# A change to a kernel

A Trainium2 kernel in raw Bass for eight cores. Each change is traced through the code before it is run; then its result is given, and at the end why.

## The inputs

From the reference program:

~~~python
D_MODEL = 2048
BATCH = 4
SEQ = 2048
DEPTH = 2
DEC_BATCH = 32
DEC_SEQ = 1
PAST_LEN = 16384
PAGE_SIZE = 128
N_HEADS = 16
KV_HEADS = 4
HEAD_DIM = 64
GROUP = N_HEADS // KV_HEADS
ATTN_W = N_HEADS * HEAD_DIM
KV_W = KV_HEADS * HEAD_DIM
WINDOW = 128
ATTN_SCALE = HEAD_DIM ** -0.5
NEG_INF = -1e30
N_BUCKETS = 32
MAX_DISTANCE = 128
CONV_W = D_MODEL // 4
CONV_K = 3
POOL_W = D_MODEL // 4
POOL_WINDOWS = (2, 4, 8, 16)
N_POOL_GROUPS = 4
POOL_GROUP = POOL_W // N_POOL_GROUPS
POOL_PREV = 15
IN_W = ATTN_W + 2 * KV_W + 3 * CONV_W + POOL_W
D_FF = 5632
DEEPNORM_ALPHA = (2 * DEPTH) ** 0.25
DEEPNORM_BETA = (8 * DEPTH) ** -0.25
LN_EPS = 1e-5
kernel_name = "hymba_swa_conv_pool_deepnorm_step"
def setup_inputs(seed: int = 0) -> dict:
    key = jax.random.key(seed)
    ks = jax.random.split(key, 24)
    nrm = lambda kk, shape, s=1.0: jax.random.normal(kk, shape, jnp.float32) * s
    wc = min(WINDOW, PAST_LEN)
    return {
        'x_prompt': nrm(ks[0], (BATCH, SEQ, D_MODEL)),
        'x_sample': nrm(ks[1], (DEC_BATCH, DEC_SEQ, D_MODEL)),
        'cache_k': nrm(ks[2], (DEPTH, DEC_BATCH, wc, KV_HEADS, HEAD_DIM)),
        'cache_v': nrm(ks[3], (DEPTH, DEC_BATCH, wc, KV_HEADS, HEAD_DIM)),
        'state_conv': nrm(ks[4], (DEPTH, DEC_BATCH, CONV_K - 1, CONV_W)),
        'state_pool': nrm(ks[5], (DEPTH, DEC_BATCH, POOL_PREV, POOL_W)),
        'state_ffn': nrm(ks[6], (DEPTH, DEC_BATCH, CONV_K - 1, 2 * D_FF)),
        'rel_table': nrm(ks[7], (N_BUCKETS, N_HEADS), 0.5),
        'w_in': nrm(ks[8], (DEPTH, D_MODEL, IN_W), D_MODEL ** -0.5),
        'conv_w': nrm(ks[9], (DEPTH, CONV_K, CONV_W), CONV_K ** -0.5),
        'pool_w': nrm(ks[10], (DEPTH, N_POOL_GROUPS, POOL_GROUP, POOL_GROUP), POOL_GROUP ** -0.5),
        'pool_scale': 1.0 + nrm(ks[11], (DEPTH, POOL_W), 0.1),
        'sinks': nrm(ks[12], (DEPTH, N_HEADS), 0.5),
        'w_o': nrm(ks[13], (DEPTH, D_MODEL, D_MODEL), D_MODEL ** -0.5 * DEEPNORM_BETA),
        'ln1_g': 1.0 + nrm(ks[14], (DEPTH, D_MODEL), 0.02),
        'ln1_b': nrm(ks[15], (DEPTH, D_MODEL), 0.02),
        'w_up': nrm(ks[16], (DEPTH, D_MODEL, 2 * D_FF), D_MODEL ** -0.5),
        'ffn_conv_w': nrm(ks[17], (DEPTH, CONV_K, 2 * D_FF), CONV_K ** -0.5),
        'w_down': nrm(ks[18], (DEPTH, D_FF, D_MODEL), D_FF ** -0.5 * DEEPNORM_BETA),
        'ln2_g': 1.0 + nrm(ks[19], (DEPTH, D_MODEL), 0.02),
        'ln2_b': nrm(ks[20], (DEPTH, D_MODEL), 0.02),
    }
~~~

## The kernel

This version passes the check below. Parts that the changes do not touch are left out, as marked.

~~~python
import contextlib
import math
import numpy as np
import concourse.bass as bass
import concourse.mybir as mybir
from concourse.bass_utils import run_bass_kernel_spmd
F32 = mybir.dt.float32
BF16 = mybir.dt.bfloat16
ALU = mybir.AluOpType
AF = mybir.ActivationFunctionType
AX = mybir.AxisListType
D = 2048
NCH = 16
SEQ = 2048
H = 260
NM = 1024
NP = H + NM
NS = 4
NT = NP + NS
INW = 3584
DFF = 5632
NPAIR = DFF // 128
NFT = 2 * NPAIR
WIN = 128
ALPHA = 4.0 ** 0.25
SCALE = 64 ** -0.5
EPS = 1e-5
NEG = -1e30
ATTNW = 1024
JBS = [12, 12, 12, 8]
SLOTS = [list(range(0, 12)), [12, 13, 14, 15, 0, 1, 2, 3, 4, 5, 6, 7],
         [8, 9, 10, 11, 0, 1, 2, 3, 4, 5, 6, 7], [12, 13, 14, 15, 8, 9, 10, 11]]
GRP = [[(128, 512), (512, 896), (896, NT)], [(256, 512), (512, 896), (896, NT)]]
XGR = [(0, 512), (512, 896), (896, NT)]
XLD = [(128, 512), (512, 896), (896, NT), (0, 128)]
XW = NT - 128
NSLOT = 4
class _Ins:
    __slots__ = ("eng", "fn", "deps", "dma", "sig", "val", "semi", "pos", "fsz")
    def __init__(self, eng, fn, dma):
        self.eng = eng
        self.fn = fn
        self.deps = set()
        self.dma = dma
        self.sig = False
        self.val = 0
        self.semi = -1
        self.pos = 0
        self.fsz = 0
class _Rec:
    def __getattr__(self, name):
        return lambda *a, **k: (name, a, k)
_REC = _Rec()
class Prog:
    ENGS = ("pe", "act", "dve", "pool", "sp")
    NDMA = 8
    def __init__(self, nc):
        self.nc = nc
        self.ins = []
        self.lastw = {}
        self.readers = {}
        self.dma_n = {e: 0 for e in self.ENGS}
        self.dma_hist = {e: [] for e in self.ENGS}
        self.npos = {e: 0 for e in self.ENGS}
    def add(self, eng, fn, reads=(), writes=(), dma=False):
        idx = len(self.ins)
        ins = _Ins(eng, fn(_REC), dma)
        psr = [r for r in reads if isinstance(r, tuple) and r[0] == "ps"]
        if psr:
            writes = list(writes) + psr
        for r in reads:
            w = self.lastw.get(r)
            if w is not None:
                ins.deps.add(w)
        for r in writes:
            w = self.lastw.get(r)
            if w is not None:
                ins.deps.add(w)
            rl = self.readers.get(r)
            if rl:
                ins.deps.update(rl)
        for r in reads:
            self.readers.setdefault(r, []).append(idx)
        for r in writes:
            self.lastw[r] = idx
            self.readers[r] = []
        if dma:
            n = self.dma_n[eng]
            self.dma_n[eng] = n + 1
            ins.semi = n % self.NDMA
            ins.val = 16 * (n // self.NDMA + 1)
            hist = self.dma_hist[eng]
            if n >= self.NDMA:
                ins.deps.add(hist[n - self.NDMA])
            hist.append(idx)
        ins.deps.discard(idx)
        ins.pos = self.npos[eng]
        self.npos[eng] += 1
        try:
            o_ = ins.fn[2].get("out")
            ins.fsz = o_.free_size() if o_ is not None else ins.fn[1][0].free_size()
        except Exception:
            ins.fsz = 0
        self.ins.append(ins)
        return idx
    def pe(self, fn, reads=(), writes=()):
        return self.add("pe", fn, reads, writes)
    def act(self, fn, reads=(), writes=()):
        return self.add("act", fn, reads, writes)
    def dve(self, fn, reads=(), writes=()):
        return self.add("dve", fn, reads, writes)
    def dma(self, eng, fn, reads=(), writes=()):
        return self.add(eng, fn, reads, writes, dma=True)
    def emit(self, final_eng="sp"):
# ... lines 115 to 125 left out
        def self_hazard(ins, p):
            if ins.eng not in ("dve", "act", "pool") or p.dma or p.eng != ins.eng:
                return False
            return True
# ... lines 130 to 143 left out
        with contextlib.ExitStack() as st:
            esem = {e: st.enter_context(nc.semaphore(f"es_{e}")) for e in self.ENGS}
            dsem = {
                e: [st.enter_context(nc.semaphore(f"ds_{e}{i}")) for i in range(self.NDMA)]
# ... lines 148 to 151 left out
            def run(engname, engobj):
                waited = {}
                for ins in per_eng[engname]:
# ... lines 155 to 165 left out
                    for key, v in need.items():
                        if waited.get(key, 0) >= v:
                            continue
                        sem = dsem[key[1]][key[2]] if key[0] == "d" else esem[key[1]]
# ... lines 170 to 198 left out
class Slabs:
    def __init__(self, P, tiles):
        self.P, self.tiles = P, tiles
        self.plan = []
        self.loaded = 0
        self.used = 0
        self.released = 0
    def load_next(self):
# ... lines 207 to 212 left out
        for h, (ap, nk) in enumerate(parts):
            self.P.dma("pool", lambda e, t=t, ap=ap, h=h, nk=nk: e.dma_start(out=t[:, h * 2048:h * 2048 + nk * nc_], in_=ap),
                       writes=[("slab", i % NSLOT, h)])
    def get(self, key):
        i = self.used
        assert self.plan[i][0] == key, (self.plan[i][0], key)
        assert i < self.loaded
        self.used += 1
        _, parts, nc_ = self.plan[i]
        t = self.tiles[i % NSLOT]
        half = parts[0][1]
        def lhs(k, m):
            o = (k // half) * 2048 + (k % half) * nc_ + m * 128
            return t[:, o:o + 128], ("slab", i % NSLOT, k // half)
        def full(k):
            o = (k // half) * 2048 + (k % half) * nc_
            return t[:, o:o + nc_], ("slab", i % NSLOT, k // half)
        lhs.full = full
        return lhs
    def release(self):
        self.released += 1
        if self.loaded < self.released + NSLOT:
            self.load_next()
def build():
    nc = bass.Bass("TRN2", target_bir_lowering=False)
    def din(name, shape, dt=F32):
        return nc.dram_tensor(name, list(shape), dt, kind="ExternalInput").ap()
    def dout(name, shape):
        return nc.dram_tensor(name, list(shape), F32, kind="ExternalOutput").ap()
# ... lines 242 to 244 left out
    ck = din("ck", [2, NS, 128, 256])
    cv = din("cv", [2, NS, 128, 256])
# ... lines 247 to 249 left out
    s_ffn = din("s_ffn", [2, 128, NFT, 8])
    s_ffn1 = din("s_ffn1", [2, NS * 2 * DFF])
# ... lines 252 to 271 left out
    vpo = dout("vpo", [2, 136, 256])
    kso = dout("kso", [2, NS, 127, 256])
    vso = dout("vso", [2, NS, 127, 256])
    convT = dout("convT", [2, 128, 4, 10])
    poolT = dout("poolT", [2, 128, 4, 75])
    ffnT = dout("ffnT", [2, 4, 128, 24, 6])
    ffno = dout("ffno", [2, NS * 2 * DFF])
    spill = nc.dram_tensor("spill", [128, NCH, XW], F32, kind="Internal").ap()
    st = contextlib.ExitStack()
    with st:
        def sb(name, shape, dt=F32):
            return st.enter_context(nc.sbuf_tensor(name, list(shape), dt))
        xT_t = sb("xT", [128, NCH, XW])
        X_t = sb("X", [128, NCH, NT], BF16)
        H_t = sb("H16", [128, 16, XW], BF16)
        slab_t = [sb(f"slab{i}", [128, 4096], BF16) for i in range(NSLOT)]
        SCW = 420
        NSCR = 6
        scr = [sb(f"scr{i}", [128, SCW]) for i in range(NSCR)]
        s1_t = sb("s1", [128, 392])
        rstd_t = sb("rstd", [128, 392])
        ident_f = sb("ident_f", [128, 128])
        ident_b = sb("ident_b", [128, 128], BF16)
        oned_b = sb("oned_b", [128, 128], BF16)
        oned_f = sb("oned_f", [128, 128])
        eps_t = sb("eps_t", [128, 2])
        lnp_s = sb("lnp_s", [128, NCH, 8])
        lna_s = sb("lna_s", [128, NCH, 8])
        cw_s = sb("cw_s", [128, 4, 6])
        fcw_s = sb("fcw_s", [128, NFT, 6])
        psc_s = sb("psc_s", [128, 4, 2])
        pw_s = sb("pw_s", [128, 8, 128], BF16)
        sk_s = sb("sk_s", [128, 2, 16])
        nsk_s = sb("nsk_s", [128, 2, 16])
        skd_s = sb("skd_s", [64, 4])
        smask = sb("smask_s", [128, 16])
        prat = sb("prat_s", [128, 64])
        stc = sb("stc", [128, 2, 4, 8])
        stp = sb("stp", [128, 2, 4, 60])
        stf = sb("stf", [128, NFT, 8])
        fst = [sb(f"fst{i}", [128, 24, 6]) for i in range(2)]
        cst = sb("cst", [128, 4, 10])
        small = sb("small", [128, 96])
        PSB = [st.enter_context(nc.psum_tensor(f"ps{i}", [128, 512], F32)) for i in range(8)]
        P = Prog(nc)
        SM = Slabs(P, slab_t)
        xT_flat = xT_t[:, :, :].rearrange("p c n -> p (c n)")
        ov = {"off": 0}
        ov_items = []
        def overlay(names, shape, dt=F32):
            per = 1
            for s in shape:
                per *= s
            nby = per * (4 if dt == F32 else 2)
            nby = (nby + 31) // 32 * 32
            o = ov["off"]
            ov["off"] = o + nby
            assert ov["off"] <= NCH * XW * 4, ov["off"]
            ov_items.append((o, o + nby, list(names)))
            v = xT_flat[:, o // 4:(o + nby) // 4]
            if dt != F32:
                v = v.bitcast(dt)
            v = v[:, 0:per]
            if len(shape) == 1:
                return v
            letters = "abcdef"[:len(shape)]
            kw = {ch: s for ch, s in zip(letters, shape)}
            return v.rearrange("p (" + " ".join(letters) + ") -> p " + " ".join(letters), **kw)
        Gt = overlay([("G", g) for g in range(2)], [16, 256])
        Vt = overlay([("V", b) for b in range(11)], [11, 256], BF16)
        Kt = overlay([("K", c, b) for c in range(2) for b in range(11)], [2, NT], BF16)
        Pt = overlay([("P", u, i) for u in range(2) for i in range(8)], [2, 8, 256], BF16)
        PTt = overlay([("PT", u, a) for u in range(2) for a in range(2)], [2, 2, 2, 4, 128], BF16)
# ... lines 345 to 354 left out
        NOV = 4
        NSA = NSCR + NOV
        SCRA0 = ov["off"]
        scra = [(scr[i][:, :], ("scr", i)) for i in range(NSCR)]
        scra += [(overlay([("scra", i)], [420]), ("scra", i)) for i in range(NOV)]
        pst = overlay([("pst", g) for g in range(4)], [4, 75])
        ctr = {"ps": 0, "scr": 0, "scra": 0, "n": 0, "acc": 0.0, "ratio": 0.0, "ring": 4}
        deferred = []
        side = []
        def ps_next():
            i = ctr["ps"] = (ctr["ps"] + 1) % ctr["ring"]
            return PSB[i], ("ps", i)
        def scr_next():
            i = ctr["scr"] % NSCR
            ctr["scr"] += 1
            return scr[i], ("scr", i)
        def scra_next():
            i = ctr["scra"] % NSA
            ctr["scra"] += 1
            return scra[i]
        def side_step():
            while side:
                try:
                    next(side[0])
                    return
                except StopIteration:
                    side.pop(0)
        def tick():
            ctr["n"] += 1
            while deferred and deferred[0][0] <= ctr["n"]:
                deferred.pop(0)[1]()
            ctr["acc"] += ctr["ratio"]
            while ctr["acc"] >= 1.0:
                ctr["acc"] -= 1.0
                side_step()
        def drain():
            while side:
                side_step()
            ctr["acc"] = 0.0
        def flush():
            while deferred:
                deferred.pop(0)[1]()
        def defer(n, fn):
            deferred.append((ctr["n"] + n, fn))
            deferred.sort(key=lambda t: t[0])
        def blks(lo, hi):
            return range(lo // 128, (hi - 1) // 128 + 1)
        def Xr(c, lo, hi):
            return [("X", c, b) for b in blks(lo, hi)]
        def xTr(c, lo, hi):
            return [("xT", c, b) for b in blks(lo, hi)]
        def Hr(c, lo, hi):
            return [("H", c, b) for b in blks(lo, hi)]
        def Hap(c, lo, hi, p0=0, p1=128):
            return H_t[p0:p1, c, lo - 128:hi - 128]
        def xTap(c, lo, hi):
            return xT_t[:, c, lo - 128:hi - 128]
        def mm(ps, psr, sl, m, ks, rhs, lo, hi):
            nk = len(ks)
            for i, k in enumerate(ks):
                lap, lres = sl(i, m)
                rap, rres = rhs(k, lo, hi)
                P.pe(lambda e, lap=lap, rap=rap, i=i: e.matmul(ps[:, 0:hi - lo], lhsT=lap, rhs=rap, start=(i == 0), stop=(i == nk - 1)),
                     reads=[lres] + rres, writes=[psr])
        def rhsX(k, lo, hi):
            return X_t[:, k, lo:hi], Xr(k, lo, hi)
        def rhsH(k, lo, hi):
            return Hap(k, lo, hi), Hr(k, lo, hi)
        K16 = list(range(16))
        def load(q, dst, src, res):
            P.dma(q, lambda e: e.dma_start(out=dst, in_=src), writes=res)
        def lnv(l, c, which):
            return lnp_s[:, c, l * 4 + which:l * 4 + which + 1]
        def lna(l, c, which):
            return lna_s[:, c, l * 4 + which:l * 4 + which + 1]
        TQ = [0, 1, 2, 3, 4, 5, 6, 7]
        for l in range(2):
            def wi(i):
                return [(w_in[l, i, 0], 8), (w_in[l, i, 1], 8)]
# ... lines 434 to 454 left out
        def load_x(i, c0, c1):
            lo, hi = XLD[i]
            P.dma("pool", lambda e: e.dma_start(out=X_t[:, c0:c1, lo:hi], in_=xg[i][:, c0:c1, :]),
                  writes=[r for c in range(c0, c1) for r in Xr(c, lo, hi)])
# ... lines 459 to 483 left out
        def evict_q(t, ps, psr, lo, hi):
            P.act(lambda e: e.activation(out=Hap(t, lo, hi), in_=ps[:, 0:hi - lo], func=AF.Copy, scale=SCALE),
                  reads=[psr], writes=Hr(t, lo, hi))
        def q_tiles(sl, tiles, lo, hi):
            for i, t in enumerate(tiles):
                ps, psr = ps_next()
                mm(ps, psr, sl, i, K16, rhsX, lo, hi)
                evict_q(t, ps, psr, lo, hi)
                tick()
        HORD = [(2 * hf + jj, ab) for hf in range(2) for jj in range(2) for ab in range(2)]
# ... lines 494 to 541 left out
                def cp(p1, o_ap, i_ap):
                    if ab == 0:
                        P.dve(lambda e: e.tensor_copy(out=o_ap, in_=i_ap), reads=[("ps", 6)], writes=[("PT", u % 2, ab)])
                    else:
                        P.act(lambda e: e.activation(out=o_ap, in_=i_ap, func=AF.Copy), reads=[("ps", 6)], writes=[("PT", u % 2, ab)])
# ... lines 547 to 571 left out
            def pv_out(u):
                gp, q0, nq = units[u]
                P.dve(lambda e: e.tensor_tensor(out=H_t[:, 4 * gp:4 * gp + 4, q0 - 128:q0 - 128 + nq],
                                                in0=PSB[7][:, 0:4 * nq].rearrange("p (j q) -> p j q", j=4),
                                                in1=rden[:, 0:4 * nq].rearrange("p (j q) -> p j q", j=4), op=ALU.mult),
                      reads=[("ps", 7), "rden"], writes=[r for j in range(4) for r in Hr(4 * gp + j, q0, q0 + nq)])
# ... lines 578 to 633 left out
            P.dve(lambda e: e.tensor_copy(out=dPT[:, :], in_=tb[:, 0:64]), reads=[("ps", 6)], writes=["dPT"])
# ... lines 635 to 707 left out
        def pool_tile(l, g, sl, mi):
# ... lines 709 to 711 left out
            for gi, (glo, hi) in enumerate(GRP[l]):
# ... lines 713 to 751 left out
                def fin(cur=cur, curr=curr, a0=a0, a0r=a0r, a=a, m=m, o=o):
                    P.dve(lambda e: e.scalar_tensor_tensor(out=Hap(12 + g, a, a + m), in0=cur[:, o:o + m], scalar=1.0 / wsz, in1=a0[:, o:o + m],
                                                           op0=ALU.mult, op1=ALU.subtract), reads=[curr, a0r], writes=Hr(12 + g, a, a + m))
                def fin2(a=a, m=m):
                    ps2, ps2r = ps_next()
                    P.pe(lambda e: e.matmul(ps2[:, 0:m], lhsT=pw_s[:, l * 4 + g, :], rhs=Hap(12 + g, a, a + m), start=True, stop=True),
                         reads=["pw"] + Hr(12 + g, a, a + m), writes=[ps2r])
                    P.act(lambda e: e.activation(out=Hap(12 + g, a, a + m), in_=ps2[:, 0:m], func=AF.Copy, scale=psc_s[:, g, l:l + 1]),
                          reads=[ps2r, "psc"], writes=Hr(12 + g, a, a + m))
                if hi != NT:
                    defer(2, fin)
                    defer(4, fin2)
                tick()
                if hi == NT:
                    so = 16 + NP - lo
                    P.dve(lambda e: e.tensor_copy(out=pst[:, g, 0:15], in_=a0[:, so - 15:so]), reads=[a0r], writes=[("pst", g)])
# ... lines 768 to 776 left out
                    def fin3(a=a, m=m):
                        fin2(a, m + 4)
                    def fin1(fin=fin, a0=a0, a0r=a0r, a=a, m=m, so=so, ws_=ws_, wsr=wsr):
                        fin()
                        P.dve(lambda e: e.scalar_tensor_tensor(out=Hap(12 + g, NP, NT), in0=ws_, scalar=1.0 / wsz, in1=a0[:, so:so + 4], op0=ALU.mult, op1=ALU.subtract),
                              reads=[a0r, wsr], writes=Hr(12 + g, NP, NT))
                    defer(2, fin1)
                    defer(4, fin3)
        def ln_group(l, which, gi, lag, final):
            lo, hi = GRP[l][gi]
            n = hi - lo
            bm = 4 + 2 * (gi % 2)
            bs = bm + 1
            yield
            yield
            while lag:
                lag.pop(0)()
            P.pe(lambda e: e.matmul(PSB[bm][:, 0:n], lhsT=oned_f[:, :], rhs=s1_t[:, 0:n], start=True, stop=True),
                 reads=["s1", "oned_f"], writes=[("ps", bm)])
            ms, msr = scr_next()
            P.act(lambda e: e.activation(out=ms[:, 0:n], in_=PSB[bm][:, 0:n], func=AF.Square), reads=[("ps", bm)], writes=[msr])
            P.dve(lambda e: e.tensor_tensor(out=ms[:, 0:n], in0=PSB[bs][:, 0:n], in1=ms[:, 0:n], op=ALU.subtract), reads=[("ps", bs), msr], writes=[msr])
            P.act(lambda e: e.activation(out=ms[:, 0:n], in_=ms[:, 0:n], func=AF.Ln, bias=eps_t[:, 0:1]), reads=[msr, "eps"], writes=[msr])
            P.act(lambda e: e.activation(out=rstd_t[:, 0:n], in_=ms[:, 0:n], func=AF.Exp, scale=-0.5), reads=[msr], writes=["rstd"])
            P.act(lambda e: e.activation(out=PSB[bs][:, 0:n], in_=rstd_t[:, 0:n], func=AF.Copy), reads=["rstd"], writes=[("ps", bs)])
            yield
            def sub(c):
                P.dve(lambda e: e.tensor_tensor(out=xTap(c, lo, hi), in0=xTap(c, lo, hi), in1=PSB[bm][:, 0:n], op=ALU.subtract),
                      reads=([("ps", bm)] if c in (0, 15) else []) + xTr(c, lo, hi), writes=xTr(c, lo, hi))
            def mul(c):
                if c % 2 == 1:
                    P.add("pool", lambda e: e.tensor_tensor(out=xTap(c, lo, hi), in0=xTap(c, lo, hi), in1=rstd_t[:, 0:n], op=ALU.mult),
                          reads=["rstd"] + xTr(c, lo, hi), writes=xTr(c, lo, hi))
                else:
                    P.dve(lambda e: e.tensor_tensor(out=xTap(c, lo, hi), in0=xTap(c, lo, hi), in1=PSB[bs][:, 0:n], op=ALU.mult),
                          reads=([("ps", bs)] if c in (0, 14) else []) + xTr(c, lo, hi), writes=xTr(c, lo, hi))
            def aff(c):
                if final:
                    P.act(lambda e: e.activation(out=xTap(c, lo, hi), in_=xTap(c, lo, hi), func=AF.Identity, scale=lnv(l, c, which), bias=lnv(l, c, which + 1)),
                          reads=["lnp"] + xTr(c, lo, hi), writes=xTr(c, lo, hi))
                else:
                    P.act(lambda e: e.activation(out=X_t[:, c, lo:hi], in_=xTap(c, lo, hi), func=AF.Identity, scale=lnv(l, c, which), bias=lnv(l, c, which + 1)),
                          reads=["lnp"] + xTr(c, lo, hi), writes=Xr(c, lo, hi))
            order = [1, 0, 3, 2, 5, 4, 7, 6, 9, 8, 11, 10, 13, 12, 15, 14]
            sub(order[0])
            affq = []
            for i, c in enumerate(order):
                if i + 1 < 16:
                    sub(order[i + 1])
                mul(c)
                affq.append(c)
                if len(affq) > 2:
                    aff(affq.pop(0))
                if final and i % 4 == 3 and i > 3:
                    store_y(i // 4 - 1, lo, hi)
                yield
            while affq:
                aff(affq.pop(0))
            if final:
                store_y(3, lo, hi)
            elif which == 2:
                a = max(lo, GRP[1][0][0])
                P.dma("sp", lambda e: e.dma_start(out=spill[:, :, a - 128:hi - 128], in_=xT_t[:, :, a - 128:hi - 128]),
                      reads=[r for c in range(16) for r in xTr(c, a, hi)], writes=[("spill", b) for b in blks(a, hi)])
        def store_y(q, lo, hi):
            a = max(lo, H)
            P.dma("sp", lambda e: e.dma_start(out=yT[:, 4 * q:4 * q + 4, a - H:hi - H], in_=xT_t[:, 4 * q:4 * q + 4, a - 128:hi - 128]),
                  reads=[r for c in range(4 * q, 4 * q + 4) for r in xTr(c, a, hi)], writes=[("o_y", lo, q)])
        def dense_ln(l, which, keys, ks, evac, final, ratio):
            sls = [SM.get(k) for k in keys]
            ng = len(GRP[l])
            for gi, (lo, hi) in enumerate(GRP[l]):
                n = hi - lo
                bs = 5 + 2 * (gi % 2)
                lag = []
                for m in range(16):
                    ps, psr = ps_next()
                    mm(ps, psr, sls[m // 4], m % 4, ks, rhsH, lo, hi)
                    if gi == ng - 1 and m % 4 == 3:
                        SM.release()
                    evac(m, ps, psr, lo, hi)
                    sq, sqr = scr_next()
                    sqb = sq[:, :].bitcast(BF16)
                    P.act(lambda e, sqb=sqb, m=m, lo=lo, hi=hi, n=n: e.activation(out=sqb[:, 0:n], in_=xTap(m, lo, hi), func=AF.Square),
                          reads=xTr(m, lo, hi), writes=[sqr])
                    def ssm(sqb=sqb, sqr=sqr, m=m, n=n, bs=bs, lo=lo, hi=hi):
                        P.pe(lambda e: e.matmul(PSB[bs][:, 0:n], lhsT=oned_b[:, :], rhs=sqb[:, 0:n], start=(m == 0), stop=(m == 15)),
                             reads=[sqr, "oned_b"], writes=[("ps", bs)])
                        if m == 1:
                            P.add("pool", lambda e: e.tensor_tensor(out=s1_t[:, 0:n], in0=xTap(0, lo, hi), in1=xTap(1, lo, hi), op=ALU.add),
                                  reads=xTr(0, lo, hi) + xTr(1, lo, hi), writes=["s1"])
                        elif m > 1:
                            P.add("pool", lambda e: e.tensor_tensor(out=s1_t[:, 0:n], in0=s1_t[:, 0:n], in1=xTap(m, lo, hi), op=ALU.add),
                                  reads=["s1"] + xTr(m, lo, hi), writes=["s1"])
                    lag.append(ssm)
                    if len(lag) > 2:
                        lag.pop(0)()
                    tick()
                if gi < ng - 1:
                    drain()
                    ctr["ratio"] = ratio
                side.append(ln_group(l, which, gi, lag, final))
                if gi == ng - 1:
                    while len(side) > 1:
                        side_step()
        def up(l, b, jj, sl, gi):
            pair = sum(JBS[:b]) + jj
            slot = SLOTS[b][jj]
            lo, hi = GRP[l][gi]
            glo = lo - 2
            m = min(hi, NP) - lo
            cvp = []
            for hv in range(2):
                tix = pair + hv * NPAIR
                fw = [fcw_s[:, tix, l * 3 + k:l * 3 + k + 1] for k in range(3)]
                ps, psr = ps_next()
                mm(ps, psr, sl, hv, K16, rhsX, glo, hi)
                if glo <= H - 4 and H <= hi:
                    o = H - 4 - glo
                    P.dve(lambda e, ps=ps, o=o: e.tensor_tensor(out=ps[:, o:o + 4], in0=ps[:, o:o + 4], in1=smask[:, 0:4], op=ALU.mult),
                          reads=["smask", psr], writes=[psr])
                cvt, cvr = scr_next()
                P.act(lambda e, cvt=cvt, ps=ps, fw=fw: e.activation(out=cvt[:, 0:m], in_=ps[:, 0:m], func=AF.Copy, scale=fw[0]),
                      reads=[psr, "fcw"], writes=[cvr])
                for k in (1, 2):
                    P.dve(lambda e, cvt=cvt, ps=ps, fw=fw, k=k: e.scalar_tensor_tensor(
                        out=cvt[:, 0:m], in0=ps[:, k:k + m], scalar=fw[k], in1=cvt[:, 0:m], op0=ALU.mult, op1=ALU.add),
                        reads=[psr, "fcw", cvr], writes=[cvr])
                if hi == NT:
                    so = NP - glo
                    fi = jj + hv * JBS[b]
                    P.act(lambda e, ps=ps, so=so, fi=fi: e.activation(out=fst[b % 2][:, fi, 0:6], in_=ps[:, so - 2:so + 4], func=AF.Copy),
                          reads=[psr], writes=[("fst", b % 2, fi)])
                cvp.append((cvt, cvr))
                tick()
            (cg, cgr), (cv_, cvr) = cvp
            P.act(lambda e: e.activation(out=cg[:, 0:m], in_=cg[:, 0:m], func=AF.Silu), reads=[cgr], writes=[cgr])
            P.dve(lambda e: e.tensor_tensor(out=Hap(slot, lo, lo + m), in0=cg[:, 0:m], in1=cv_[:, 0:m], op=ALU.mult),
                  reads=[cgr, cvr], writes=Hr(slot, lo, lo + m))
        def sample_ffn(l, b):
            JB = JBS[b]
# ... lines 918 to 930 left out
                P.dve(lambda e, c_=c_, sv=sv, wv=wv: e.tensor_tensor(out=c_, in0=sv[:, :, 0, :], in1=wv[0], op=ALU.mult), reads=["stf", "fcw"], writes=[str_])
                P.dve(lambda e, t_=t_, sv=sv, wv=wv: e.tensor_tensor(out=t_, in0=sv[:, :, 1, :], in1=wv[1], op=ALU.mult), reads=["stf", "fcw"], writes=[str_])
# ... lines 933 to 948 left out
        def layer(l):
            R0 = GRP[l][0][0]
            G = GRP[l]
            allov = [r for it in ov_items for r in it[2]]
            allxT = [("xT", c, b) for c in range(16) for b in range(1, 11)]
            def aux_loads():
                gate = Xr(15, 0, 128) if l == 0 else []
                def gload(dst, src, res):
                    P.dma("sp", lambda e: e.dma_start(out=dst, in_=src), reads=gate, writes=res)
                gload(Gt[:, 0:8, :], gtab[:, 0:8, :], [("G", 0)])
                gload(dtab[0:64, :], dtab_d, ["dtab"])
                load("pool", kmask[:, :], kmask_d, ["kmask"])
                load("pool", kcT[:, :, :, :], ckT[l], [("kcT", s) for s in range(NS)])
                load("pool", veff[:, :, :], cvk[l], [("veff", s) for s in range(NS)])
                P.dve(lambda e: e.memset(onerow[:, :], 1.0), writes=["onerow"])
                if l == 0:
                    load("pool", pw_s[:, :, :], pool_w, ["pw"])
                    gload(cw_s[:, :, :], conv_w, ["cw"])
                    gload(psc_s[:, :, :], pool_scale, ["psc"])
                    gload(stc[:, :, :, :], s_conv, ["stc"])
                    gload(stp[:, :, :, :], s_pool, ["stp"])
                gload(Gt[:, 8:16, :], gtab[:, 8:16, :], [("G", 1)])
                if l == 0:
                    gload(lnp_s[:, :, :], lnp, ["lnp"])
                    gload(fcw_s[:, :, :], ffn_cw, ["fcw"])
                gload(stf[:, :, :], s_ffn[l], ["stf"])
                for s in range(NS):
                    P.dma("sp", lambda e, s=s: e.dma_start(out=kso[l, s], in_=ck[l, s, 1:128, :]), writes=[("o_ks", l, s)])
                    P.dma("sp", lambda e, s=s: e.dma_start(out=vso[l, s], in_=cv[l, s, 1:128, :]), writes=[("o_vs", l, s)])
                P.dma("sp", lambda e: e.dma_start(out=ffno[l], in_=s_ffn1[l]), writes=[("o_ffno", l)])
            nfirst = 2 if l == 0 else 4
            qs = [SM.get(("in", l, i)) for i in range(nfirst)]
            for gi, (lo, hi) in enumerate(G):
                if gi == 2:
                    drain()
                    if l == 1:
                        fence(P, allxT, allov)
                for i in range(nfirst):
                    q_tiles(qs[i], (2 * i, 2 * i + 1), lo, hi)
                    if gi == 2:
                        SM.release()
            aux_loads()
            KG = ([(0, 512)] if l == 0 else [(128, 512)]) + XGR[1:]
            slk = SM.get(("in", l, 4))
            for c in range(2):
                for lo, hi in KG:
# ... lines 995 to 997 left out
                    kr = [("K", c, b) for b in blks(lo, hi)]
                    if hi == NT:
                        kt, ktr = scr_next()
                        P.act(lambda e, kt=kt, ps=ps, n=n: e.activation(out=kt[:, 0:132], in_=ps[:, n - 132:n], func=AF.Copy), reads=[psr], writes=[ktr])
                        P.dma("sp", lambda e, kt=kt, c=c: e.dma_start(out=kpT[l, c], in_=kt[:, 0:132]), reads=[ktr], writes=[("o_kp", l, c)])
                    P.act(lambda e, ps=ps, lo=lo, hi=hi, n=n, c=c: e.activation(out=Kt[:, c, lo:hi], in_=ps[:, 0:n], func=AF.Copy),
                          reads=[psr], writes=kr)
                    tick()
# ... lines 1006 to 1065 left out
            def maybe_reload():
                if not side:
                    while len(reloaded) < SCRA0 // (XW * 4):
                        reload(len(reloaded))
            def pool_pair(i):
                sl = SM.get(("in", l, 12 + i))
                for t in range(2):
                    pool_tile(l, 2 * i + t, sl, t)
                    maybe_reload()
                SM.release()
# ... lines 1076 to 1078 left out
            conv_pair(2)
            drain()
            ctr["ratio"] = 0.0
            flush()
            maybe_reload()
            P.dma("sp", lambda e: e.dma_start(out=convT[l], in_=cst[:, :, :]), reads=[("cst", j) for j in range(4)], writes=[("o_conv", l)])
            P.dma("sp", lambda e: e.dma_start(out=poolT[l], in_=pst[:, :, :]), reads=[("pst", g) for g in range(4)], writes=[("o_pool", l)])
            while len(reloaded) < 16:
                reload(len(reloaded))
            ctr["ring"] = 4
            for i in range(4):
                sl = SM.get(("o", l, 1, i))
                for mi in range(4):
                    m = 4 * i + mi
                    for lo, hi in G:
                        ps, psr = ps_next()
                        mm(ps, psr, sl, mi, list(range(8, 16)), rhsH, lo, hi)
                        sc = ALPHA if l == 0 else lna(0, m, 2)
                        P.dve(lambda e, ps=ps, lo=lo, hi=hi, m=m, sc=sc: e.scalar_tensor_tensor(
                            out=xTap(m, lo, hi), in0=xTap(m, lo, hi), scalar=sc, in1=ps[:, 0:hi - lo], op0=ALU.mult, op1=ALU.add),
                            reads=[psr, "lna"] + xTr(m, lo, hi), writes=xTr(m, lo, hi))
                        tick()
                SM.release()
            def ev_wo2(m, ps, psr, lo, hi):
                if l == 0:
                    P.dve(lambda e: e.tensor_tensor(out=xTap(m, lo, hi), in0=xTap(m, lo, hi), in1=ps[:, 0:hi - lo], op=ALU.add),
                          reads=[psr] + xTr(m, lo, hi), writes=xTr(m, lo, hi))
                else:
                    P.dve(lambda e: e.scalar_tensor_tensor(out=xTap(m, lo, hi), in0=ps[:, 0:hi - lo], scalar=lna(0, m, 3), in1=xTap(m, lo, hi),
                                                           op0=ALU.add, op1=ALU.add), reads=[psr, "lna"] + xTr(m, lo, hi), writes=xTr(m, lo, hi))
            dense_ln(l, 0, [("o", l, 0, i) for i in range(4)], list(range(8)), ev_wo2, False, 1.5)
            pr = 0
            ahead = 0
            for b in range(4):
                jj = ahead
                if b == 0:
                    sls = [SM.get(("up", l, p)) for p in range(3)]
                    ctr["ratio"] = 2.0
                    for gi in range(3):
                        if gi == 2:
                            drain()
                            ctr["ratio"] = 0.0
                        for p in range(3):
                            up(l, 0, p, sls[p], gi)
                            if gi == 2:
                                SM.release()
                    jj = 3
                for p in range(jj, JBS[b]):
                    sl = SM.get(("up", l, pr + p))
                    for gi in range(3):
                        up(l, b, p, sl, gi)
                    SM.release()
                sample_ffn(l, b)
                ahead = 0
                if b < 3:
                    for p in range(2):
                        sl = SM.get(("up", l, pr + JBS[b] + p))
                        for gi in range(3):
                            up(l, b + 1, p, sl, gi)
                        SM.release()
                    ahead = 2
                    for i in range(8):
                        sl = SM.get(("dn", l, b, i))
                        for mi in range(2):
                            m = 2 * i + mi
                            for lo, hi in G:
                                ps, psr = ps_next()
                                mm(ps, psr, sl, mi, SLOTS[b], rhsH, lo, hi)
                                if b == 0:
                                    P.dve(lambda e, ps=ps, lo=lo, hi=hi, m=m: e.scalar_tensor_tensor(
                                        out=xTap(m, lo, hi), in0=xTap(m, lo, hi), scalar=lna(l, m, 0), in1=ps[:, 0:hi - lo], op0=ALU.mult, op1=ALU.add),
                                        reads=[psr, "lna"] + xTr(m, lo, hi), writes=xTr(m, lo, hi))
                                elif b == 1:
                                    P.dve(lambda e, ps=ps, lo=lo, hi=hi, m=m: e.scalar_tensor_tensor(
                                        out=xTap(m, lo, hi), in0=ps[:, 0:hi - lo], scalar=lna(l, m, 1), in1=xTap(m, lo, hi), op0=ALU.add, op1=ALU.add),
                                        reads=[psr, "lna"] + xTr(m, lo, hi), writes=xTr(m, lo, hi))
                                else:
                                    P.dve(lambda e, ps=ps, lo=lo, hi=hi, m=m: e.tensor_tensor(
                                        out=xTap(m, lo, hi), in0=xTap(m, lo, hi), in1=ps[:, 0:hi - lo], op=ALU.add),
                                        reads=[psr] + xTr(m, lo, hi), writes=xTr(m, lo, hi))
                                tick()
                        SM.release()
                pr += JBS[b]
            def ev_dn(m, ps, psr, lo, hi):
                P.dve(lambda e: e.tensor_tensor(out=xTap(m, lo, hi), in0=xTap(m, lo, hi), in1=ps[:, 0:hi - lo], op=ALU.add),
                      reads=[psr] + xTr(m, lo, hi), writes=xTr(m, lo, hi))
            dense_ln(l, 2, [("dl", l, i) for i in range(4)], SLOTS[3], ev_dn, l == 1, 1.5)
            ctr["ratio"] = 2.0
            if l == 1:
                drain()
        layer(0)
        layer(1)
        P.emit()
        build.stats = P.stats
# ... lines 1173 to 1182 left out
_CACHE = {}
def make_in_maps(x_prompt, x_sample, cache_k, cache_v, state_conv, state_pool, state_ffn,
# ... lines 1185 to 1193 left out
    bias = rel_table[bucket]
    ii = np.arange(128)[:, None]
    jj = np.arange(256)[None, :]
# ... lines 1197 to 1199 left out
    gt = np.where(valid[:, :, None], bias[np.clip(dist, 0, WIN - 1)], np.float32(NEG)).astype(np.float32)
# ... lines 1201 to 1216 left out
    def chan(a):
        return np.ascontiguousarray(a.reshape(a.shape[0], -1, 128).transpose(2, 1, 0))
# ... lines 1219 to 1227 left out
    GB, GC, HH, PI = 12, 16, 20, 24
# ... lines 1229 to 1287 left out
        for i, (lo, hi) in enumerate(XLD):
# ... lines 1289 to 1340 left out
def kernel(**inputs):
    if "nc" not in _CACHE:
        _CACHE["nc"] = build()
    nc = _CACHE["nc"]
    in_maps = make_in_maps(**inputs)
    res = run_bass_kernel_spmd(nc, in_maps, core_ids=list(range(8)))
    return assemble(res.results)
~~~

## The check

Each version is built for the chip and then run in the instruction-level simulator with its race detector on. The run must end, and the outputs must be finite and agree with the reference within bounds. A version can fail by a data race, a semaphore race, a deadlock, NaN or inf, wrong values, a read of memory that it has not written, or a refusal by the build. The simulator fills memory that was never written with NaN and refuses most reads of bytes that still belong to an earlier tile. The race detector takes semaphore waits and drains, with what follows from them, as order. Queue order serves between TensorE's matmuls and transposes, except in the row-tile case below; on another engine it does not order a compute instruction's write after an earlier compute instruction's read, whatever the distance. It also counts as data races, when nothing orders them, two engines on one PSUM bank and 32-partition quadrant, reads included; two matmuls from different row tiles of one tiling mode into one bank and quadrant; and two Pool instructions in which different Q7 cores both read or both write the same 16 partitions, the cores being counted from each operand's start partition. A wait on an engine's compute instruction covers its earlier compute instructions. Most reads of SBUF or PSUM bytes last written under another tensor's name are refused, padding included.

## Change 1, to the kernel above

~~~diff
--- before.py
+++ after.py
@@ -35,6 +35,7 @@
 XLD = [(128, 512), (512, 896), (896, NT), (0, 128)]
 XW = NT - 128
 NSLOT = 4
+NFIRST = 4
 class _Ins:
     __slots__ = ("eng", "fn", "deps", "dma", "sig", "val", "semi", "pos", "fsz")
     def __init__(self, eng, fn, dma):
@@ -288,8 +289,6 @@
         SCW = 420
         NSCR = 6
         scr = [sb(f"scr{i}", [128, SCW]) for i in range(NSCR)]
-        s1_t = sb("s1", [128, 392])
-        rstd_t = sb("rstd", [128, 392])
         ident_f = sb("ident_f", [128, 128])
         ident_b = sb("ident_b", [128, 128], BF16)
         oned_b = sb("oned_b", [128, 128], BF16)
@@ -312,6 +311,7 @@
         fst = [sb(f"fst{i}", [128, 24, 6]) for i in range(2)]
         cst = sb("cst", [128, 4, 10])
         small = sb("small", [128, 96])
+        rstd_t = [sb(f"rstd{i}", [128, 392]) for i in range(2)]
         PSB = [st.enter_context(nc.psum_tensor(f"ps{i}", [128, 512], F32)) for i in range(8)]
         P = Prog(nc)
         SM = Slabs(P, slab_t)
@@ -358,7 +358,7 @@
         scra = [(scr[i][:, :], ("scr", i)) for i in range(NSCR)]
         scra += [(overlay([("scra", i)], [420]), ("scra", i)) for i in range(NOV)]
         pst = overlay([("pst", g) for g in range(4)], [4, 75])
-        ctr = {"ps": 0, "scr": 0, "scra": 0, "n": 0, "acc": 0.0, "ratio": 0.0, "ring": 4}
+        ctr = {"ps": 0, "scr": 0, "scra": 0, "n": 0, "acc": 0.0, "ratio": 0.0, "ring": 4, "pool": (1, 3)}
         deferred = []
         side = []
         def ps_next():
@@ -782,34 +782,42 @@
                               reads=[a0r, wsr], writes=Hr(12 + g, NP, NT))
                     defer(2, fin1)
                     defer(4, fin3)
-        def ln_group(l, which, gi, lag, final):
+        def hscr(slot, n):
+            return H_t[:, slot, :].bitcast(F32)[:, 0:n], Hr(slot, 128, NT)
+        def ln_tiles(which, gi, n):
+            return hscr((14 if which == 0 else 6) + gi % 2, n) + (rstd_t[gi % 2][:, 0:n], [("rstd", gi % 2)])
+        def ln_stats(l, which, gi, lag, final):
             lo, hi = GRP[l][gi]
             n = hi - lo
             bm = 4 + 2 * (gi % 2)
             bs = bm + 1
-            yield
-            yield
+            s1, s1r, rstd, rr = ln_tiles(which, gi, n)
             while lag:
                 lag.pop(0)()
-            P.pe(lambda e: e.matmul(PSB[bm][:, 0:n], lhsT=oned_f[:, :], rhs=s1_t[:, 0:n], start=True, stop=True),
-                 reads=["s1", "oned_f"], writes=[("ps", bm)])
-            ms, msr = scr_next()
-            P.act(lambda e: e.activation(out=ms[:, 0:n], in_=PSB[bm][:, 0:n], func=AF.Square), reads=[("ps", bm)], writes=[msr])
-            P.dve(lambda e: e.tensor_tensor(out=ms[:, 0:n], in0=PSB[bs][:, 0:n], in1=ms[:, 0:n], op=ALU.subtract), reads=[("ps", bs), msr], writes=[msr])
-            P.act(lambda e: e.activation(out=ms[:, 0:n], in_=ms[:, 0:n], func=AF.Ln, bias=eps_t[:, 0:1]), reads=[msr, "eps"], writes=[msr])
-            P.act(lambda e: e.activation(out=rstd_t[:, 0:n], in_=ms[:, 0:n], func=AF.Exp, scale=-0.5), reads=[msr], writes=["rstd"])
-            P.act(lambda e: e.activation(out=PSB[bs][:, 0:n], in_=rstd_t[:, 0:n], func=AF.Copy), reads=["rstd"], writes=[("ps", bs)])
-            yield
+            P.pe(lambda e: e.matmul(PSB[bm][:, 0:n], lhsT=oned_f[:, :], rhs=s1, start=True, stop=True),
+                 reads=s1r + ["oned_f"], writes=[("ps", bm)])
+            P.act(lambda e: e.activation(out=rstd, in_=PSB[bm][:, 0:n], func=AF.Square), reads=[("ps", bm)], writes=rr)
+            P.dve(lambda e: e.tensor_tensor(out=rstd, in0=PSB[bs][:, 0:n], in1=rstd, op=ALU.subtract), reads=[("ps", bs)] + rr, writes=rr)
+            P.act(lambda e: e.activation(out=rstd, in_=rstd, func=AF.Ln, bias=eps_t[:, 0:1]), reads=rr + ["eps"], writes=rr)
+            P.act(lambda e: e.activation(out=rstd, in_=rstd, func=AF.Exp, scale=-0.5), reads=rr, writes=rr)
+            P.act(lambda e: e.activation(out=PSB[bs][:, 0:n], in_=rstd, func=AF.Copy), reads=rr, writes=[("ps", bs)])
+            side.append(ln_norm(l, which, gi, final))
+        def ln_norm(l, which, gi, final):
+            lo, hi = GRP[l][gi]
+            n = hi - lo
+            bm = 4 + 2 * (gi % 2)
+            bs = bm + 1
+            _, _, rstd, rr = ln_tiles(which, gi, n)
             def sub(c):
                 P.dve(lambda e: e.tensor_tensor(out=xTap(c, lo, hi), in0=xTap(c, lo, hi), in1=PSB[bm][:, 0:n], op=ALU.subtract),
-                      reads=([("ps", bm)] if c in (0, 15) else []) + xTr(c, lo, hi), writes=xTr(c, lo, hi))
-            def mul(c):
-                if c % 2 == 1:
-                    P.add("pool", lambda e: e.tensor_tensor(out=xTap(c, lo, hi), in0=xTap(c, lo, hi), in1=rstd_t[:, 0:n], op=ALU.mult),
-                          reads=["rstd"] + xTr(c, lo, hi), writes=xTr(c, lo, hi))
+                      reads=[("ps", bm)] + xTr(c, lo, hi), writes=xTr(c, lo, hi))
+            def mul(c, pool):
+                if pool:
+                    P.add("pool", lambda e: e.tensor_tensor(out=xTap(c, lo, hi), in0=xTap(c, lo, hi), in1=rstd, op=ALU.mult),
+                          reads=rr + xTr(c, lo, hi), writes=xTr(c, lo, hi))
                 else:
                     P.dve(lambda e: e.tensor_tensor(out=xTap(c, lo, hi), in0=xTap(c, lo, hi), in1=PSB[bs][:, 0:n], op=ALU.mult),
-                          reads=([("ps", bs)] if c in (0, 14) else []) + xTr(c, lo, hi), writes=xTr(c, lo, hi))
+                          reads=[("ps", bs)] + xTr(c, lo, hi), writes=xTr(c, lo, hi))
             def aff(c):
                 if final:
                     P.act(lambda e: e.activation(out=xTap(c, lo, hi), in_=xTap(c, lo, hi), func=AF.Identity, scale=lnv(l, c, which), bias=lnv(l, c, which + 1)),
@@ -817,18 +825,17 @@
                 else:
                     P.act(lambda e: e.activation(out=X_t[:, c, lo:hi], in_=xTap(c, lo, hi), func=AF.Identity, scale=lnv(l, c, which), bias=lnv(l, c, which + 1)),
                           reads=["lnp"] + xTr(c, lo, hi), writes=Xr(c, lo, hi))
-            order = [1, 0, 3, 2, 5, 4, 7, 6, 9, 8, 11, 10, 13, 12, 15, 14]
-            sub(order[0])
+            sub(0)
             affq = []
-            for i, c in enumerate(order):
-                if i + 1 < 16:
-                    sub(order[i + 1])
-                mul(c)
+            for c in range(16):
+                if c + 1 < 16:
+                    sub(c + 1)
+                mul(c, c % 4 in ctr["pool"])
                 affq.append(c)
                 if len(affq) > 2:
                     aff(affq.pop(0))
-                if final and i % 4 == 3 and i > 3:
-                    store_y(i // 4 - 1, lo, hi)
+                if final and c % 4 == 3 and c > 3:
+                    store_y(c // 4 - 1, lo, hi)
                 yield
             while affq:
                 aff(affq.pop(0))
@@ -842,14 +849,19 @@
             a = max(lo, H)
             P.dma("sp", lambda e: e.dma_start(out=yT[:, 4 * q:4 * q + 4, a - H:hi - H], in_=xT_t[:, 4 * q:4 * q + 4, a - 128:hi - 128]),
                   reads=[r for c in range(4 * q, 4 * q + 4) for r in xTr(c, a, hi)], writes=[("o_y", lo, q)])
-        def dense_ln(l, which, keys, ks, evac, final, ratio):
+        def dense_ln(l, which, keys, ks, evac, final):
             sls = [SM.get(k) for k in keys]
             ng = len(GRP[l])
+            ctr["pool"] = (1,)
             for gi, (lo, hi) in enumerate(GRP[l]):
                 n = hi - lo
                 bs = 5 + 2 * (gi % 2)
+                s1, s1r, _, _ = ln_tiles(which, gi, n)
+                ctr["ratio"] = (0.0, 1.2, 0.7)[gi]
                 lag = []
                 for m in range(16):
+                    if m == 1:
+                        drain()
                     ps, psr = ps_next()
                     mm(ps, psr, sls[m // 4], m % 4, ks, rhsH, lo, hi)
                     if gi == ng - 1 and m % 4 == 3:
@@ -859,26 +871,26 @@
                     sqb = sq[:, :].bitcast(BF16)
                     P.act(lambda e, sqb=sqb, m=m, lo=lo, hi=hi, n=n: e.activation(out=sqb[:, 0:n], in_=xTap(m, lo, hi), func=AF.Square),
                           reads=xTr(m, lo, hi), writes=[sqr])
-                    def ssm(sqb=sqb, sqr=sqr, m=m, n=n, bs=bs, lo=lo, hi=hi):
+                    def ssm(sqb=sqb, sqr=sqr, m=m, n=n, bs=bs, lo=lo, hi=hi, s1=s1, s1r=s1r):
                         P.pe(lambda e: e.matmul(PSB[bs][:, 0:n], lhsT=oned_b[:, :], rhs=sqb[:, 0:n], start=(m == 0), stop=(m == 15)),
                              reads=[sqr, "oned_b"], writes=[("ps", bs)])
                         if m == 1:
-                            P.add("pool", lambda e: e.tensor_tensor(out=s1_t[:, 0:n], in0=xTap(0, lo, hi), in1=xTap(1, lo, hi), op=ALU.add),
-                                  reads=xTr(0, lo, hi) + xTr(1, lo, hi), writes=["s1"])
+                            P.add("pool", lambda e: e.tensor_tensor(out=s1, in0=xTap(0, lo, hi), in1=xTap(1, lo, hi), op=ALU.add),
+                                  reads=xTr(0, lo, hi) + xTr(1, lo, hi), writes=s1r)
                         elif m > 1:
-                            P.add("pool", lambda e: e.tensor_tensor(out=s1_t[:, 0:n], in0=s1_t[:, 0:n], in1=xTap(m, lo, hi), op=ALU.add),
-                                  reads=["s1"] + xTr(m, lo, hi), writes=["s1"])
+                            P.add("pool", lambda e: e.tensor_tensor(out=s1, in0=s1, in1=xTap(m, lo, hi), op=ALU.add),
+                                  reads=s1r + xTr(m, lo, hi), writes=s1r)
                     lag.append(ssm)
                     if len(lag) > 2:
                         lag.pop(0)()
                     tick()
-                if gi < ng - 1:
-                    drain()
-                    ctr["ratio"] = ratio
-                side.append(ln_group(l, which, gi, lag, final))
-                if gi == ng - 1:
-                    while len(side) > 1:
+                if final and gi == ng - 1:
+                    ctr["pool"] = (1, 3)
+                    while side:
                         side_step()
+                    ln_stats(l, which, gi, lag, final)
+                else:
+                    defer(3, lambda gi=gi, lag=lag: ln_stats(l, which, gi, lag, final))
         def up(l, b, jj, sl, gi):
             pair = sum(JBS[:b]) + jj
             slot = SLOTS[b][jj]
@@ -971,14 +983,12 @@
                 if l == 0:
                     gload(lnp_s[:, :, :], lnp, ["lnp"])
                     gload(fcw_s[:, :, :], ffn_cw, ["fcw"])
-                gload(stf[:, :, :], s_ffn[l], ["stf"])
-                for s in range(NS):
-                    P.dma("sp", lambda e, s=s: e.dma_start(out=kso[l, s], in_=ck[l, s, 1:128, :]), writes=[("o_ks", l, s)])
-                    P.dma("sp", lambda e, s=s: e.dma_start(out=vso[l, s], in_=cv[l, s, 1:128, :]), writes=[("o_vs", l, s)])
-                P.dma("sp", lambda e: e.dma_start(out=ffno[l], in_=s_ffn1[l]), writes=[("o_ffno", l)])
             nfirst = 2 if l == 0 else 4
             qs = [SM.get(("in", l, i)) for i in range(nfirst)]
             for gi, (lo, hi) in enumerate(G):
+                if gi == 1:
+                    while len(side) > 1:
+                        side_step()
                 if gi == 2:
                     drain()
                     if l == 1:
@@ -1099,6 +1109,7 @@
                             reads=[psr, "lna"] + xTr(m, lo, hi), writes=xTr(m, lo, hi))
                         tick()
                 SM.release()
+            P.dma("sp", lambda e: e.dma_start(out=stf[:, :, :], in_=s_ffn[l]), writes=["stf"])
             def ev_wo2(m, ps, psr, lo, hi):
                 if l == 0:
                     P.dve(lambda e: e.tensor_tensor(out=xTap(m, lo, hi), in0=xTap(m, lo, hi), in1=ps[:, 0:hi - lo], op=ALU.add),
@@ -1106,23 +1117,28 @@
                 else:
                     P.dve(lambda e: e.scalar_tensor_tensor(out=xTap(m, lo, hi), in0=ps[:, 0:hi - lo], scalar=lna(0, m, 3), in1=xTap(m, lo, hi),
                                                            op0=ALU.add, op1=ALU.add), reads=[psr, "lna"] + xTr(m, lo, hi), writes=xTr(m, lo, hi))
-            dense_ln(l, 0, [("o", l, 0, i) for i in range(4)], list(range(8)), ev_wo2, False, 1.5)
+            dense_ln(l, 0, [("o", l, 0, i) for i in range(4)], list(range(8)), ev_wo2, False)
             pr = 0
             ahead = 0
             for b in range(4):
                 jj = ahead
                 if b == 0:
-                    sls = [SM.get(("up", l, p)) for p in range(3)]
-                    ctr["ratio"] = 2.0
+                    sls = [SM.get(("up", l, p)) for p in range(NFIRST)]
+                    ctr["ratio"] = 1.9
+                    ctr["pool"] = (0, 1, 3)
                     for gi in range(3):
+                        if gi == 1:
+                            while len(side) > 1:
+                                side_step()
+                            ctr["ratio"] = 2.0
                         if gi == 2:
                             drain()
                             ctr["ratio"] = 0.0
-                        for p in range(3):
+                        for p in range(NFIRST):
                             up(l, 0, p, sls[p], gi)
                             if gi == 2:
                                 SM.release()
-                    jj = 3
+                    jj = NFIRST
                 for p in range(jj, JBS[b]):
                     sl = SM.get(("up", l, pr + p))
                     for gi in range(3):
@@ -1158,12 +1174,19 @@
                                         reads=[psr] + xTr(m, lo, hi), writes=xTr(m, lo, hi))
                                 tick()
                         SM.release()
+                if b == 0:
+                    gt = [("fst", 0, 0)]
+                    for s in range(NS):
+                        P.dma("sp", lambda e, s=s: e.dma_start(out=kso[l, s], in_=ck[l, s, 1:128, :]), reads=gt, writes=[("o_ks", l, s)])
+                        P.dma("sp", lambda e, s=s: e.dma_start(out=vso[l, s], in_=cv[l, s, 1:128, :]), reads=gt, writes=[("o_vs", l, s)])
+                    P.dma("sp", lambda e: e.dma_start(out=ffno[l], in_=s_ffn1[l]), reads=gt, writes=[("o_ffno", l)])
                 pr += JBS[b]
             def ev_dn(m, ps, psr, lo, hi):
                 P.dve(lambda e: e.tensor_tensor(out=xTap(m, lo, hi), in0=xTap(m, lo, hi), in1=ps[:, 0:hi - lo], op=ALU.add),
                       reads=[psr] + xTr(m, lo, hi), writes=xTr(m, lo, hi))
-            dense_ln(l, 2, [("dl", l, i) for i in range(4)], SLOTS[3], ev_dn, l == 1, 1.5)
-            ctr["ratio"] = 2.0
+            dense_ln(l, 2, [("dl", l, i) for i in range(4)], SLOTS[3], ev_dn, l == 1)
+            ctr["ratio"] = 1.5
+            ctr["pool"] = (1, 3)
             if l == 1:
                 drain()
         layer(0)
~~~

### Trace

**Step 1. The diff, in order.**
- `NFIRST = 4`: a count of first "up" slabs, where 3 was used.
- `s1_t` and `rstd_t` (2 × 392 fp32) leave; `rstd0` and `rstd1` (2 × 392 fp32) arrive.
- `ctr["pool"]`: which `c % 4` go to Pool in `mul`.
- `hscr`, `ln_tiles`: s1 lives in H16 slots 14/15 (`which` 0) or 6/7 (`which` 2), rstd in `rstd_t[gi % 2]`.
- `ln_group` becomes `ln_stats` (plain call) and `ln_norm` (generator). Banks stay 4/5 and 6/7; channel order becomes 0..15; every `sub` and DVE `mul` names its bank.
- `dense_ln`: ratios (0, 1.2, 0.7), `drain()` at m == 1, stats by `defer(3, ...)` except in the final last group.
- `aux_loads` loses the stf load and the kso, vso, ffno copies; stf moves behind the first wo half, the copies behind b == 0, reading `("fst", 0, 0)`.
- The q loop and the up loop gain a partial drain at gi == 1; four slabs are held in up.

**Step 2. Space and operands.** The bytes per partition removed and added are both 3136, so the total is unchanged. `H_t[:, slot, :]` is 1160 bf16, which becomes 580 fp32, at least 392. Slot offset is 2320·slot bytes, a multiple of 4, so the Trainium skill's SBUF page rule on operand start alignment holds given an aligned base. Pool reads and writes only SBUF here: s1, xT, rstd. The DVE `subtract` takes one PSUM input, bank bs, and one SBUF input. The fp32 matmul keeps `oned_f` and an fp32 moving operand. All legal.

**Step 3. Does s1 land on live H data?** For `which` 0, slots 14 and 15 hold pool branch results, last read by `list(range(8, 16))` in the first wo half. That half is recorded before `dense_ln`, which reads slots 0..7. `s1r` is `Hr(slot, 128, NT)`, blocks 1..10, so the first Pool write takes deps on those PE reads. fp32 columns 0..391 cover bf16 columns 128..911, inside those blocks. Up with b = 0 writes slots 0..11; slots 14/15 come at b = 1, jj = 2 and 3, far later. For `which` 2, `SLOTS[3]` is 12..15 and 8..11, while 6/7 were last read by the b = 2 down product, already recorded.

**Step 4. Does layer 1's q write slot 6 before the deferred stats read it?** gi = 2 uses slot 6. The last tick of m = 15 is N, the entry is N+3. q tiles 0, 1, 2 tick N+1, N+2, N+3, so `ln_stats` is recorded after tile 2 and before tile 6's `evict_q`. Tile 6 then waits through the `Hr` readers. Slot 7 belongs to gi = 1, whose stats ran inside gi = 2.

**Step 5. Scratch life under the longer lag.** After m = 15, `lag` holds m = 14 and 15, in scratch A and A+1. In the next group m = 0, 1, 2 take A+2, A+3, A+4, then the tick of m = 2 calls `ln_stats`, which pops both. Five of six buffers are in use, so A is not reused. After `which` 0's last group, up p = 0 takes A+2 and A+3 with two ticks, p = 1 takes A+4, and its tick is the third: again five. `ms` is gone, so the stats themselves take none. After `which` 2 the q tiles take none.

**Step 6. Banks.** ssm of gi = 2 starts bank 5 at m = 2 (first pop), where `ln_norm(0)` reads bank 5 as rstd. `ln_norm(0)` was appended at gi = 1, m = 2. It needs 17 nexts; 14 ticks at 1.2 give 16 or 17, and `drain()` at gi = 2, m = 1 finishes the rest before the pop. Stats of gi = 1 use 6/7, stats of gi = 2 use 4/5 again. `ps_next` rings over 0..3 here. Each bank access lists `("ps", ...)`, which `add` turns into a write as well, so engines on one bank are chained; the PSUM page of the Trainium skill demands exactly that per bank and quadrant.

**Step 7. rstd reuse.** gi = 0 and gi = 2 share `rstd0`. `ln_stats(2)` is recorded after `ln_norm(0)` was drained, and `rr` carries the Pool reads. Pool after Pool also waits, since `self_hazard` returns True; that also covers the warning that the Q7 cores do not order one another.

**Step 8. Is X normalised before its readers?** Up gi = 0 in layer 0 reads 126..511, group 0, done at gi = 2, m = 1. At gi = 1, eight ticks have passed, so `side` holds at most norm(1) and norm(2), norm(2) surely appended. `while len(side) > 1` ends norm(1), and up gi = 1 reads 510..895, all finished. gi = 2 drains. q in layer 1 has the same shape, with 8 tiles in gi = 0. In layer 0's q, `side` is empty and the loop is void. The fence for xT comes after the gi = 2 drain, so the spill DMA in norm(2)'s tail is already recorded.

**Step 9. xT order.** ssm reads xT(m) raw; the last two are popped inside `ln_stats`, before `ln_norm` may be stepped. Neither up nor q writes xT in that gap. Group edges 512 and 896 fall on 128 blocks, so groups do not share names.

**Step 10. The final layer.** At gi = 2 stats(1) ran at m = 2; `while side` ends norm(1); `ln_stats(2)` runs directly and `drain()` follows `dense_ln`. Stores: at c = 7, affines 0..5 are recorded and `store_y(0)` reads 0..3; at c = 11 affines reach 9 for q = 1; at c = 15 they reach 13 for q = 2; q = 3 is in the tail after the remaining affines.

**Step 11. Slabs.** `dense_ln` releases four in its last group, so used equals released and loaded is released + 4 while the plan lasts. Four gets pass `assert i < self.loaded`. Keys still come as up 0, 1, 2, 3, then `jj = NFIRST` gives 4. In gi = 2 slab p is released after its own matmuls, and the refill of its slot waits for them.

**Step 12. Moved DMAs.** stf is read in `sample_ffn`, first after b = 0's ups, and the load is recorded before `dense_ln`. In layer 1 its write waits for layer 0's readers. The kso, vso and ffno copies run DRAM to DRAM into their own outputs, and `("fst", 0, 0)` was written by up jj = 0 with hi == NT. Later ACT writes of that tile wait for nine DMAs, all earlier in the record. Dependencies point only backwards, so no cycle arises.

**Step 13. Unseen lines.** `sample_ffn`, `emit`, `conv_tile` and the score code are partly left out; whether one names `s1_t` or the old `rstd_t` cannot be read, and nothing is guessed.

**Step 14. Weighing.** No fault was met. The riskiest new access is s1 in H slot 6 across the layer boundary, closed by `defer(3, ...)` falling at tile 2 with `s1r` tracked over the whole slot; next is the scratch lag, at five of six. The forecast is that the version passes.

Verdict before the run: it passes the check (chance of passing: 88 in 100).

### Result

The version passed the check. It also gave the right result on a Trainium2 chip.

## Why change 1 passed

A near version produced NaN or inf:

~~~text
NonfiniteError: H16 has 21 nan elements, 0.25634765625%
~~~

From that version to this one:

~~~diff
--- before.py
+++ after.py
@@ -312,4 +312,5 @@
         cst = sb("cst", [128, 4, 10])
         small = sb("small", [128, 96])
+        rstd_t = [sb(f"rstd{i}", [128, 392]) for i in range(2)]
         PSB = [st.enter_context(nc.psum_tensor(f"ps{i}", [128, 512], F32)) for i in range(8)]
         P = Prog(nc)
@@ -785,7 +786,5 @@
             return H_t[:, slot, :].bitcast(F32)[:, 0:n], Hr(slot, 128, NT)
         def ln_tiles(which, gi, n):
-            sa = (14 if which == 0 else 2) + gi % 2
-            ra = 12 + gi % 2 if which == 0 else (0, 1, 8)[gi]
-            return hscr(sa, n) + hscr(ra, n)
+            return hscr((14 if which == 0 else 6) + gi % 2, n) + (rstd_t[gi % 2][:, 0:n], [("rstd", gi % 2)])
         def ln_stats(l, which, gi, lag, final):
             lo, hi = GRP[l][gi]
~~~

The weakest place is the boundary from layer 0 to layer 1. The s1 sum of the last group lives in H16, and `defer(3, ...)` records `ln_stats` only after q tiles 0, 1 and 2 have been evicted. Inside it, `lag.pop(0)()` still adds channels 14 and 15 into s1, and the matmul then reads s1. With base 6 that is slot 6, whose q tile comes four tiles later, so `evict_q` overwrites only dead scratch.

The near version put this s1 in slot 2. Tile 2 is evicted first, then the two Pool adds rewrite bf16 columns 128 to 911 of it as fp32. Group 1 is rewritten later, but columns 256 to 511 keep fp32 bytes. Low halves of fp32 words read as bf16 are sometimes NaN. 21 of 8192 elements fits that; 8192 equals 64 × 128, likely one head's query block in the unprinted score code. The message does not name the reader.

The near version also kept group 1's rstd in slot 1, where q tile 1 lands before its normalisation has finished; `rstd_t` removes that. The rule comes from the code: `add` orders accesses as recorded, so a write recorded too early is kept in the wrong order.

The trace in hindsight. Step 4 decided it: stats are recorded after tile 2 and before tile 6's `evict_q`. It leaves out that the two lagged adds also write s1 there; step 9 has the late pops but looks only at xT. Step 7 treats rstd reuse between groups, not the boundary clash that the separate tiles avoid. The counts recomputed (five of six scratch buffers, 17 nexts, nine DMAs, 3136 bytes) hold. Step 13 left `sample_ffn`, `emit`, `conv_tile` and the score code open; the pass settles that no stale name breaks the build or the run.

To carry over. When scratch is overlaid on a tensor and its last writes or reads are deferred past a phase boundary, count the ticks and check that the next phase's first write to that slot is recorded after them; dependency tracking keeps the recorded order, even a wrong one.
